# A change to a kernel

A Trainium2 kernel in raw Bass. Each change is traced through the code before it is run; then its result is given, and at the end why.

## The inputs

From the reference program:

~~~python
D_MODEL = 1024
BATCH = 1
SEQ = 256
DEPTH = 2
DEC_BATCH = 8
DEC_SEQ = 8
PAST_LEN = 1024
PAGE_SIZE = 128
D_MIX = D_MODEL
D_A = D_MIX // 2
H_A = 4
DV_A = D_A // H_A
DQK_A = DV_A // 2
D_B = D_MIX - D_A
H_B = 4
DK_B = D_B // H_B
DV_B = D_B // H_B
CONV_W = 4
CHUNK = 64
Q_BLOCK = 128
D_FF = 2816
N_EXPERTS = 8
TOP_K = 2
D_FF_E = 2816
ALPHA = (2 * DEPTH) ** 0.25
BETA_INIT = (8 * DEPTH) ** -0.25
LN_EPS = 1e-5
N_DENSE = (DEPTH + 1) // 2
N_MOE = DEPTH // 2
A_Q = 2 * H_A * DQK_A
A_K = 2 * H_A * DQK_A
A_V = H_A * DV_A
B_QKV = 3 * D_B
B_BETA = H_B
B_DECAY = H_B
B_GATE = D_B
D_IN = A_Q + A_K + A_V + B_QKV + B_BETA + B_DECAY + B_GATE
SPLIT_IDX = (A_Q, A_Q + A_K, A_Q + A_K + A_V, A_Q + A_K + A_V + B_QKV,
             A_Q + A_K + A_V + B_QKV + B_BETA, A_Q + A_K + A_V + B_QKV + B_BETA + B_DECAY)
kernel_name = 'hymba_diffattn_gdn_deepnorm_adaln_step'
~~~

The reference program's inputs, by name, type and shape:

~~~text
x_prompt: float32 [1, 256, 1024]
x_sample: float32 [8, 8, 1024]
cache_k: float32 [2, 80, 128, 4, 128]
cache_v: float32 [2, 80, 128, 4, 128]
state_conv: float32 [2, 8, 3, 1536]
state_delta: float32 [2, 8, 4, 128, 128]
page_table: int32 [8, 8]
c_prompt: float32 [1, 1024]
c_sample: float32 [8, 1024]
w_in: float32 [2, 1024, 3592]
w_out: float32 [2, 1024, 1024]
lam_params: float32 [2, 4, 64]
subln_a: float32 [2, 128]
conv_w: float32 [2, 4, 1536]
a_log: float32 [2, 4]
dt_bias: float32 [2, 4]
norm_b: float32 [2, 128]
ada_w: float32 [2, 1024, 6144]
ada_b: float32 [2, 6144]
ln1_g: float32 [2, 1024]
ln1_b: float32 [2, 1024]
ln2_g: float32 [2, 1024]
ln2_b: float32 [2, 1024]
dense_w_up: float32 [1, 1024, 5632]
dense_w_down: float32 [1, 2816, 1024]
moe_router: float32 [1, 1024, 8]
moe_router_b: float32 [1, 8]
moe_w_up: float32 [1, 8, 1024, 5632]
moe_w_down: float32 [1, 8, 2816, 1024]
~~~

## The kernel

This version passes the check below. Parts that the changes do not touch are left out, as marked.

~~~python
from contextlib import ExitStack
import math
import numpy as np
import concourse.bass as bass
from concourse import mybir
ALU = mybir.AluOpType
ACT = mybir.ActivationFunctionType
AX = mybir.AxisListType
F32 = mybir.dt.float32
I32 = mybir.dt.int32
P = 128
D = 1024
KT = D // P
# ... lines 14 to 16 left out
NS = NSEQ * DSEQ
# ... lines 18 to 27 left out
NE = 8
# ... lines 29 to 37 left out
TILES = [(0, 128), (128, 128), (256, 64)]
# ... lines 39 to 55 left out
C_ID, C_TRI, C_TRIS, C_SAME, C_LEV = 0, 128, 256, 320, 384
# ... lines 57 to 74 left out
XN = 512
# ... lines 76 to 80 left out
PARTS = [[(64, 2, 0, 0), (32, 4, 64, 64)], [(64, 2, 128, 0), (32, 4, 96, 64)]]
# ... lines 82 to 102 left out
def constant_tables():
# ... lines 104 to 110 left out
    for n, s in enumerate(LEVELS):
# ... lines 112 to 154 left out
def trunk_kernel(nc, x_p, x_s, cache_k, cache_v, st_conv, st_delta, ptab, c_p, c_s, w_in, w_out, lam_p,
# ... lines 156 to 158 left out
    with ExitStack() as ctx:
# ... lines 160 to 163 left out
        ps = ctx.enter_context(nc.psum_tensor("ps", [P, 8, 512], F32))
# ... lines 165 to 194 left out
        C = sb("C", [P, NC])
        onesm = sb("onesm", [P, P])
# ... lines 197 to 201 left out
        wr = sb("wr", [P, KT + 3, NE])
        small = sb("small", [P, 128])
        route = sb("route", [P, 3, 3, NE + 1])
        cls = sb("cls", [P, NE], I32)
        order = sb("order", [P, NE], I32)
# ... lines 207 to 209 left out
        brb = sb("brb", [P, NE])
# ... lines 211 to 252 left out
        hrow = cut(3 * D).rearrange("p (a n) -> p a n", a=3)
# ... lines 254 to 256 left out
        Sel, SelG = [cut(3 * XN).rearrange("p (a t) -> p a t", a=3) for _ in range(2)]
# ... lines 258 to 260 left out
        yout = hrow
# ... lines 262 to 271 left out
        tri = C[:, C_TRI:C_TRI + P]
# ... lines 273 to 379 left out
        s_hrT = sem("h_rows_psum")
        s_hr = sem("h_rows")
        s_sel = sem("experts_chosen")
        s_pos = sem("slots_counted")
        s_route = sem("routing_ready")
        s_tab2 = sem("late_tables_loaded")
        s_prep = sem("selection_ready")
# ... lines 387 to 401 left out
        s_fa = sem("expert_summed")
# ... lines 403 to 430 left out
        def by_code(eng, i, code):
            c = eng.value_load(cls[0:1, i:i + 1], min_val=0, max_val=8)
            leaves = LAYOUTS[i]
            def chain(k):
                if k == len(leaves) - 1:
                    code(leaves[k])
                    return
                with eng.If(c < k + 1):
                    code(leaves[k])
                with eng.Else():
                    chain(k + 1)
            chain(0)
# ... lines 443 to 445 left out
        def tables(sp):
# ... lines 447 to 458 left out
            for n, v in enumerate((ln1_g, ln1_b, ln2_g, ln2_b)):
# ... lines 460 to 462 left out
        def late_tables(sp):
# ... lines 464 to 474 left out
            ld_late(brb[:], m_rb[0:1, :].to_broadcast([P, NE]))
        N_TABLES, N_LATE = 16 * 15, 16 * 11
        @block.sync
        def _(sp):
# ... lines 479 to 492 left out
            def mlp(w_up, w_dn, pos, e=0):
# ... lines 494 to 497 left out
                for d in range(4):
                    for n, (f0, nf) in enumerate(DN_ROWS):
# ... lines 500 to 505 left out
            for l in range(DEPTH):
# ... lines 507 to 527 left out
                def v_pages(s):
                    numbers = [sp.value_load(pt_sb[0:1, bass.ds(s * NPG + p, 1)], min_val=0, max_val=NPOOL - 1) for p in range(NPG)]
                    for p, pg in enumerate(numbers):
# ... lines 531 to 543 left out
                else:
                    sp.wait_ge(s_route, 1)
                    for i, ranks in enumerate(STAGES):
                        ids = [sp.value_load(order[0:1, r:r + 1], min_val=0, max_val=NE - 1) for r in ranks]
                        ups = [mw_up[0, bass.ds(e, 1)].rearrange("o a b -> (o a) b") for e in ids]
                        dns = [mw_dn[0, bass.ds(e, 1)].rearrange("o a b -> (o a) b") for e in ids]
# ... lines 550 to 588 left out
        def _(pool):
            nc.gpsimd.memset(onesm[:], 1.0).then_inc(s_ones, 1)
# ... lines 591 to 602 left out
            for l in range(DEPTH):
# ... lines 604 to 607 left out
                def pages(s):
                    numbers = [pool.value_load(pt_sb[0:1, bass.ds(s * NPG + p, 1)], min_val=0, max_val=NPOOL - 1) for p in range(NPG)]
                    for p, pg in enumerate(numbers):
# ... lines 611 to 620 left out
                for p, pg in enumerate(numbers):
# ... lines 622 to 639 left out
            nc.gpsimd.memset(mixT[:], 0.0).then_inc(s_fa, KT)
            pool.wait_ge(s_fa, KT)
            pool.wait_ge(s_out, 16 * 8 * DEPTH)
            nc.gpsimd.memset(hrow[64:P, 2, :], 0.0).then_inc(s_hr, 1)
# ... lines 644 to 649 left out
        def _(pe):
# ... lines 651 to 670 left out
            def fill(n, b):
                for _ in range(n):
                    mm(ps[:, b, 0:P], onesm[:], mean1[:], start=True, stop=True)
            def two_tiles(w, b, rhs, n=NTOK, nk=KT, first=True, last=True):
                for o in range(2):
                    for k in range(nk):
                        m = mm(ps[:, b + o, 0:n], w[:, k, o * P:(o + 1) * P], rhs[:, k, 0:n],
                               start=(first and k == 0), stop=(last and k == nk - 1))
                return m
            def narrow(w, b, m=None):
                for k in range(KT):
                    g = 32 * (k % 4)
                    if m is not None:
                        h_block(m, k)
                    i = mm(ps[g:g + 32, b, 0:NTOK], w[:, k:k + 4, :].rearrange("p k n -> p (k n)"), hT[:, k, :],
                           start=(k < 4), stop=(k >= 4))
                i.then_inc(s_nar, 1)
            def narrow_rows(n, b):
                pe.wait_ge(s_narc, n + 1)
                for t, (c0, nt) in enumerate(TILES):
                    m = mm(ps[0:nt, b, 8 * t:8 * t + 8], lnv[:, c0:c0 + nt], C[:, C_GRP:C_GRP + 8], start=True, stop=True)
                return m
            def h_block(m, k):
                pe.wait_ge(s_h, KT * m + k + 1)
                pe.wait_ge(s_hs, 4 * m + k // 2 + 1)
            def first_tiles(w, b, m):
                for k in range(KT):
                    h_block(m, k)
                    for o in range(2):
                        i = mm(ps[:, b + o, 0:NTOK], w[:, k, o * P:(o + 1) * P], hT[:, k, :], start=(k == 0), stop=(k == KT - 1))
                return i
            def up(pos, e, nff, rhs, n):
                for j in range(UP):
                    b = 4 * (j % 2)
                    if j >= 2:
                        pe.wait_ge(s_ff, nff + j - 1)
                    w = take(pos + 2 * j, e)
                    (two_tiles(w, b, rhs, n) if j else first_tiles(w, b, 1)).then_inc(s_chunk, 1)
                    w = take(pos + 2 * j + 1, e)
                    two_tiles(w, b + 2, rhs, n).then_inc(s_chunk, 1)
                pe.wait_ge(s_ff, nff + UP)
            def dense():
                up(POS_MLP[0], 0, 0, hT, NTOK)
                for d in range(4):
                    for i, (f0, nf) in enumerate(DN_ROWS):
                        w = take(POS_MLP[0] + 2 * UP + 3 * d + i)
                        for o in range(2):
                            for k in range(nf):
                                m = mm(ps[:, 2 * d + o, 0:NTOK], w[:, k, o * P:(o + 1) * P], ff[:, f0 + k, :],
                                       start=(i == 0 and k == 0), stop=(i == 2 and k == nf - 1))
                        m.then_inc(s_chunk, 1 + (MLP_POS - MLP_CH if d == 3 and i == 2 else 0))
                    if d:
                        ln_mean(3, (2 * d - 2, 2 * d - 1))
            def take_moe(i, p, nk, W):
                pe.wait_ge(*moe_full(i, p))
# ... lines 726 to 735 stand in the diff
                n = segs[0][1]
                c, part, q = j // 4, j // 2 % 2, j % 2
                W = BGROUPS[c][1]
                if q == 0 and n <= 256:
                    if part == 0:
                        pe.wait_ge(s_bs, 6 * i + c)
                    else:
                        pe.wait_ge(s_bf, 6 * i + c)
                elif q == 0:
                    if part == 0:
                        pe.wait_ge(s_bf, 6 * i + c)
                    else:
                        pe.wait_ge(s_bs, 6 * i + c + 1)
                w = take_moe(i, up_turn(0, j), 4, W)
                for kk in range(4):
                    k = 4 * q + kk
                    if j < 2:
                        pe.wait_ge(s_xe, KT * i + max(k + 1, 2 if n <= 256 else 4))
                    for t in range(W // P):
                        if n <= 256:
                            m = mm(ps[:, 2 * part + t // 2, 256 * (t % 2):256 * (t % 2) + n], w[:, kk, t * P:(t + 1) * P], XEs[i][:, k, 0:n],
                                   start=(k == 0 and t % 2 == 0), stop=(k == KT - 1 and t % 2 == 1))
                        else:
                            for h in range(2):
                                m = mm(ps[:, 2 * h + t // 2, 256 * (t % 2):256 * (t % 2) + n // 2], w[:, kk, t * P:(t + 1) * P],
                                       XEs[i][:, k, n // 2 * h:n // 2 * (h + 1)],
                                       start=(k == 0 and t % 2 == 0), stop=(k == KT - 1 and t % 2 == 1))
                m.then_inc(s_chunk, 1)
            def small_up(segs, j, i):
                g, j = j // 8, j % 24
                c0, M = segs[1 + g // 3]
                G = groups_of(M)
                c, part, q = j // 8, j // 4 % 2, j % 4
                W = GROUPS[c][1]
                if q == 0:
                    pe.wait_ge(s_sf, 6 * i + g)
                w = take_moe(i, up_turn(1, 24 * (g // 3) + j), 2, W)
                for kk in range(2):
                    k = 2 * q + kk
                    if j == 0 and kk == 0:
                        pe.wait_ge(s_xe, KT * (i + 1))
                    x = XEs[i][:, k, c0:c0 + M]
                    if G == 1:
                        for t in range(W // P):
                            m = mm(ps[:, 4 + 2 * part + t // 4, (t % 4) * P:(t % 4) * P + M], w[:, kk, t * P:(t + 1) * P], x,
                                   start=(k == 0 and t % 4 == 0), stop=(k == KT - 1 and (t % 4 == 3 or t == W // P - 1)))
                    else:
                        m = columns_up(4 + part, M, G, c, k, x, w[:, kk, :])
                m.then_inc(s_chunk, 1)
            def columns_up(bank, M, G, c, k, x, w):
                W = GROUPS[c][1]
                if G == 4 and c == 2:
                    for r in range(2):
                        for g in range(4 - 2 * r):
                            m = mm(ps[M * g:M * (g + 1), bank, P * r:P * (r + 1)], x, w[:, 512 * r + P * g:512 * r + P * (g + 1)],
# ... lines 791 to 812 left out
            def down_big(segs, d, i):
# ... lines 814 to 816 left out
                for ff_ in range(nf):
# ... lines 818 to 823 left out
                    for r, (r0, nr) in enumerate(TILES):
# ... lines 825 to 833 left out
            def down_small(segs, d, i):
                e, d = d // 12, d % 12
                M = segs[1 + e][1]
# ... lines 837 to 853 left out
            def turn_rows(segs, i):
# ... lines 855 to 859 left out
                for r, nr in enumerate((P, segs[0][1] - P)):
# ... lines 861 to 908 left out
            def two_experts(segs, i):
                n_act, n_dve = 2 * i, 3 * i
                pack(segs, i)
                for x in range(2):
                    c0, n = segs[x]
                    for j in range(0, 24, 2):
# ... lines 915 to 927 left out
                        if n == 96:
                            for M, G, t0, _ in PARTS[x]:
                                for h in range(2):
# ... lines 931 to 933 left out
                                    for kk in range(2):
                                        k = 2 * (q + h) + kk
                                        m = columns_up(2 * part + (G == 4), M, G, c, k, XEs[i][:, k, t0:t0 + M], w[:, kk, :])
# ... lines 937 to 983 left out
                fill(10, 7)
# ... lines 985 to 995 left out
            fill(24, 7)
            pe.wait_ge(s_tab, N_TABLES)
            pe.wait_ge(s_ones, 10)
            for b, n in enumerate((100, 96, 64, 72)):
                m = tr(ps[:, 0, b * P:b * P + n], vrow[0:n, b, :], ident[0:n, 0:n])
            m.then_inc(s_vecT, 1)
            for k in range(KT):
                if k >= 4:
                    pe.wait_ge(s_lnin, k - 3)
                for t, (c0, nt) in enumerate(TILES):
# ... lines 1006 to 1027 left out
            for l in range(DEPTH):
# ... lines 1029 to 1036 left out
                fill(10, 3)
# ... lines 1038 to 1048 left out
                def value_rows(c, w, t):
                    c0, nt = TILES[t]
# ... lines 1051 to 1057 left out
                def l2_sums(b):
# ... lines 1059 to 1063 left out
                    for o in range(2):
                        m = mm(ps[:, 6 + o, 0:NTOK], onesm[:], ctmp[:, o, :], start=True, stop=True)
# ... lines 1066 to 1077 left out
                for t, (c0, nt) in enumerate(TILES):
# ... lines 1079 to 1105 left out
                for u, (h, qt) in enumerate(units):
# ... lines 1107 to 1220 left out
                fill(12, 7)
                pe.wait_ge(s_bt, l + 1)
                pe.wait_ge(s_l2d, 4 * (l + 1))
                def prepare(T):
                    c0, nt = TILES[T]
                    triT, same = tri, onesm[:]
# ... lines 1227 to 1245 left out
                def levels(tiles):
                    nt, w = P, len(tiles)
                    for v in range(7):
                        for x, T in enumerate(tiles):
                            i0 = 17 * l + w * v + x
                            LM_, X_ = c3(PREP[T][8], nt), c3(PREP[T][9], nt)
                            if v == 0:
                                X_ = ident.rearrange("p (o t) -> p o t", o=1).to_broadcast([P, H, P])
                                if x == 1:
                                    fill(16, 7)
# ... lines 1256 to 1263 left out
                        if 1 <= v <= H:
# ... lines 1265 to 1268 left out
                            mm(ps[:, 4 + g % 2, 0:NTOK], onesm[:], ctmp[:, g % 2, :], start=True, stop=True).then_inc(s_os, 1)
                        for x, T in enumerate(tiles if v else ()):
# ... lines 1271 to 1322 left out
                def prompt_right(T):
                    c0, nt = TILES[T]
# ... lines 1325 to 1329 left out
                def turn_right(T):
                    nt = TILES[T][1]
# ... lines 1332 to 1335 left out
                def new_values(T):
                    nt = TILES[T][1]
# ... lines 1338 to 1355 left out
                def norm_sum(T, b):
                    n = H * TILES[T][1]
                    pe.wait_ge(s_goq, 3 * l + T + 1)
                    mm(ps[:, b, 0:n], onesm[:], sG[:, 0:n], start=True, stop=True).then_inc(s_gos, 1)
                def meanwhile(ks, n):
# ... lines 1361 to 1363 left out
                    if l or not ks:
                        fill(n, 6)
                def all_outputs():
# ... lines 1367 to 1404 left out
                    m.then_inc(s_gR, 1)
                    sample_level(2, 1)
                    turn_right(2)
                    sample_level(2, 2)
                    if l == 0:
                        ada_turn(1, 0, 7)
                    new_values(2)
                    fill(2, 1)
                    n = 3 * l + 2
                    pe.wait_ge(s_gv, n + 1)
                    for h in range(H):
                        m = mm(ps[:, 4, h * P:h * P + NS], c3(vn, P)[0:NS, h, :], c3(QK2, NS)[0:NS, h, :], start=True, stop=True)
                    m.then_inc(s_gO, 1)
                    for h in range(H):
                        if h == 2:
                            if l == 0:
                                pe.wait_ge(*mods(1))
                            norm_sum(2, 7)
                        pe.wait_ge(s_gkm, H * l + h + 1)
                        if h >= 2:
                            pe.wait_ge(s_gSc, 34 * l + 2 + 8 * (h - 1))
                        for s in range(NSEQ):
                            m = mm(ps[:, (5, 2)[h % 2] + s // 4, (s % 4) * P:(s % 4 + 1) * P],
                                   kdm[h % 2][s // 4][:, (s % 4) * P:(s % 4 + 1) * P],
                                   c3(vn, P)[:, h, :], start=True, stop=True)
                        m.then_inc(s_gS, 1)
                prepare(0)
                fill(20, 7)
                pe.wait_ge(s_lm, 17 * l + 1)
                pe.wait_ge(s_gkd, 3 * l + 1)
                prepare(1)
                levels((0, 1))
                pe.wait_ge(s_g2c, 17 * l + 14)
                all_outputs()
                fill(10, 0)
                pe.wait_ge(s_mB, 3 * (l + 1))
                pe.wait_ge(s_mA, H * (l + 1))
                for c in range(4):
                    if c == 1:
                        pe.wait_ge(s_gSc, 34 * l + 34)
                    w = take(POS_WO[l] + c)
                    two_tiles(w, 2 * c, mixT).then_inc(s_chunk, 1)
                    if c:
                        ln_mean(4 * l + 1, (2 * c - 2, 2 * c - 1))
                ln(4 * l + 1, 6)
                ln(4 * l + 2)
                fill(10, 3)
                if l == 0:
                    dense()
                else:
                    narrow(wr, 7, 2 * l + 1)
                    narrow_rows(DEPTH, 6).then_inc(s_rt, 1)
                    def token_rows(t):
                        c0, nt = TILES[t]
                        for k in range(KT):
# ... lines 1460 to 1477 stand in the diff
                        by_code(pe, i, lambda segs: (three_experts if i < 2 else two_experts)(segs, i))
                ln(4 * l + 3, 6 if l == 0 else 0)
            for k in range(KT):
                pe.wait_ge(s_lnin, KT * 8 + k + 1)
                for t, (c0, nt) in enumerate(TILES):
                    m = tr(ps[0:nt, 2 * t + k // 4, (k % 4) * P:(k % 4 + 1) * P], xT[:, k, c0:c0 + nt], ident)
                if k % 4 == 3:
                    m.then_inc(s_yT, 1)
        @block.scalar
        def _(act):
            A = nc.scalar.activation
            link = Chain(act, s_ca)
            def ln_exp_table():
                nc.scalar.preload_act_table_set("natural_log_exp_and_others")
            def ln_stats(n):
                for p in range(4):
                    act.wait_ge(s_xc, 4 * n + p + 1)
                    A(sq[:, 2 * p:2 * p + 2, :], xc[:, 2 * p:2 * p + 2, :], ACT.Square).then_inc(s_sq, 1)
                act.wait_ge(s_mean, 2 * n + 2)
                link(A(lnv[:], ps[:, 1, 0:NTOK], ACT.Ln, bias=cols[:, 0:1]))
                A(rstd[:, 0, :], lnv[:], ACT.Exp, scale=-0.5).then_inc(s_rstd, 1)
            def ln_mod(n, l, half):
                if n > 0:
                    ln_stats(n)
                act.wait_ge(*mods(l, half))
                for k in range(KT):
                    act.wait_ge(s_xn, 4 * n + k // 2 + 1)
                    A(hT[:, k, 0:SEQ], xc[:, k, 0:SEQ], ACT.Identity, scale=mod[:, l, 24 * half + 8 + k, 0:1],
                      bias=mod[:, l, 24 * half + k, 0:1]).then_inc(s_h, 1)
            def ln_post(n, l, half):
                ln_stats(n)
                for k in range(KT):
                    act.wait_ge(s_xn, 4 * n + k // 2 + 1)
                    c = 32 * half + 8 * l + k
                    A(xT[:, k, :], xc[:, k, :], ACT.Identity, scale=vecT[:, 2, c:c + 1],
                      bias=vecT[:, 2, c + 16:c + 17]).then_inc(s_lnin, 1)
            def rinv(out, psum, scale, bias, last):
                act.wait_ge(*last)
                link(A(lnv[:, 0:psum.shape[-1]], psum, ACT.Ln, scale=scale, bias=cols[:, 1:2]))
                return A(out, lnv[:, 0:psum.shape[-1]], ACT.Exp, scale=-0.5, **({"bias": bias} if bias is not None else {}))
            act.wait_ge(s_vecT, 1)
            act.wait_ge(s_ones, 10)
            cps = ps[:, 0, 3 * P:3 * P + 72]
            A(vecT[:, 0, 0:100], ps[:, 0, 0:100], ACT.Copy).then_inc(s_vec, 1)
            A(vecT[:, 1, 0:96], ps[:, 0, P:P + 96], ACT.Copy).then_inc(s_vec, 1)
            A(vecT[:, 2, 0:64], ps[:, 0, 2 * P:2 * P + 64], ACT.Copy).then_inc(s_vec, 1)
            link(A(siluC[:, :, 0:1], cps[:, 0:8].rearrange("p (k o) -> p k o", o=1), ACT.Silu))
            A(siluC[:, :, 1:9], cps[:, 8:72].rearrange("p (s k) -> p k s", k=8), ACT.Silu).then_inc(s_vec, 1)
            ln_exp_table()
            def mod_rows(l, q, bank):
                act.wait_ge(s_chunk, ada_pos(l, q, KT - 1) + 1)
                if l or q:
                    act.wait_ge(s_adT, 3 * l + q)
                A(mrow, ps[:, bank, :], ACT.Copy).then_inc(s_adE, 1)
            ln_stats(0)
            for l in range(DEPTH):
# ... lines 1534 to 1669 left out
                def decays(T):
                    c0, nt = TILES[T]
# ... lines 1672 to 1679 left out
                def decayed_keys(T):
                    nt = TILES[T][1]
# ... lines 1682 to 1690 left out
                def levels(tiles):
                    for v in range(1, 7):
                        for x, T in enumerate(tiles):
# ... lines 1694 to 1702 left out
                def right_rows(T):
                    nt = TILES[T][1]
# ... lines 1705 to 1710 left out
                def value_rows(T):
                    nt = TILES[T][1]
                    act.wait_ge(s_gV, 3 * l + T + 1)
                    A(vn[0:nt, :], ps[0:nt, 3 if T == 2 else 1, :], ACT.Copy).then_inc(s_gv, 1)
                def out_squares(T):
                    nt = TILES[T][1]
# ... lines 1717 to 1725 left out
                def out_rstd(T):
                    n = H * TILES[T][1]
# ... lines 1728 to 1766 left out
                def pack(segs, i):
                    N = columns(segs)
                    for k in range(KT):
                        act.wait_ge(s_xeT, KT * i + k + 1)
                        A(XEs[i][:, k, 0:N], ps[:, k, 0:N], ACT.Copy).then_inc(s_xe, 1)
# ... lines 1772 to 1796 left out
                def silu_small(segs, g, i):
                    M = segs[1 + g // 3][1]
# ... lines 1799 to 1808 left out
                def turn_small(segs, g, i):
                    M = segs[1 + g // 3][1]
# ... lines 1811 to 1840 left out
                def two_experts(segs, i):
                    pack(segs, i)
                    for x in range(2):
# ... lines 1844 to 1864 left out
                        if n == 96:
                            M, G, t0, _ = PARTS[x][0]
                            for g in range(G):
                                m = A(frow[t0 % P:t0 % P + M, t0 // P, 512 * g:512 * (g + 1)], ps[M * g:M * (g + 1), 4, :], ACT.Copy)
                        elif n == P:
                            m = A(frow[:, x, 0:512], ps[:, 4, :], ACT.Copy)
                        else:
                            r0, nr, b = TALL[x][0]
                            t0 = segs[x][0] + r0
                            m = A(frow[t0 % P:t0 % P + nr, t0 // P, :].rearrange("p (b n) -> p b n", b=2), ps[0:nr, b:b + 2, :], ACT.Copy)
# ... lines 1875 to 1885 left out
                else:
                    act.wait_ge(s_out, 16 * 8 * DEPTH)
                    for t, (c0, nt) in enumerate(TILES):
                        act.wait_ge(s_hrT, t + 1)
                        A(hrow[0:nt, t, :].rearrange("p (a n) -> p a n", a=2), ps[0:nt, 2 * t:2 * t + 2, :], ACT.Copy).then_inc(s_hr, 1)
                    act.wait_ge(s_rtm, 1)
                    A(small[:, 72:96], small[:, 72:96], ACT.Exp).then_inc(s_rte, 1)
                    act.wait_ge(s_route, 2)
                    for i in range(N_ST):
                        by_code(act, i, lambda segs: (three_experts if i < 2 else two_experts)(segs, i))
# ... lines 1896 to 1901 left out
        def _(dve):
# ... lines 1903 to 1965 left out
            for l in range(DEPTH):
# ... lines 1967 to 2014 left out
                def value_copies(c):
                    dve.wait_ge(s_chunk, POS_VO[l] + c + 1)
                    for t, (c0, nt) in enumerate(TILES):
# ... lines 2018 to 2114 left out
                def level_mask(T, v):
                    nt = TILES[T][1]
# ... lines 2117 to 2121 left out
                def decay_sums(T):
                    c0, nt = TILES[T]
# ... lines 2124 to 2138 left out
                def first_masks(T):
                    c0, nt = TILES[T]
                    n = 3 * l + T
                    Gb_, bbs_, QK_, XT_, qd_, kd_, DT_, LT_, LM_, X_, PP_ = PREP[T]
                    mask = (C[0:nt, C_TRIS:C_TRIS + nt] if T == 2 else tri).rearrange("p (o t) -> p o t", o=1).to_broadcast([nt, H, nt])
# ... lines 2144 to 2157 left out
                def level_update(T, v, lev, i0, i1):
                    nt = TILES[T][1]
# ... lines 2160 to 2174 left out
                def levels(tiles):
                    for v in range(7):
                        for x, T in enumerate(tiles):
# ... lines 2178 to 2182 left out
                def right_side(T):
                    c0, nt = TILES[T]
# ... lines 2185 to 2202 left out
                def mix(T):
                    c0, nt = TILES[T]
# ... lines 2205 to 2216 left out
                                                ALU.mult)
                        m.then_inc(s_gkm, 1)
                    dve.wait_ge(s_gR, 3 * l + 3)
                    dve.wait_ge(s_gkd, 3 * l + 3)
                    masked_keys(0)
                    masked_keys(1)
                    dve.wait_ge(s_gO, 3 * l + 3)
                    V.tensor_tensor(c3(oG, nt), c3(ps[:, 4, :], nt), c3(qd2, nt), ALU.add).then_inc(s_goa, 1)
                    if l == 0:
                        mod_add(1, 0, 7)
                    for h in range(H):
                        dve.wait_ge(s_gS, 6 * l + 3 + h)
                        for s in range(NSEQ):
                            V.scalar_tensor_tensor(out=Ss[:, s, h, :], in0=Ss[:, s, h, :], scalar=c3(Gb2, nt)[:, h, 8 * s + 7:8 * s + 8],
                                                   in1=ps[:, (5, 2)[h % 2] + s // 4, (s % 4) * P:(s % 4 + 1) * P], op0=ALU.mult, op1=ALU.add
                                                   ).then_inc(s_gSc, 1)
                        if h + 2 < H:
                            masked_keys(h + 2)
                        if h == 1:
                            mix(2)
                prepare(0)
                prepare(1)
                dve.wait_ge(s_out, 16 * (8 * l + 6))
                levels((0, 1))
                right_side(0)
                decay_sums(2)
                prompt_state(0)
                right_side(1)
                first_masks(2)
                kT = pB[:, 4:8, SEQ:NTOK]
                dve.wait_ge(s_g2c, 17 * l + 14)
                V.memset(kqp[:, :, NSEQ:NSEQ + 1, :], 0.0)
                for h in range(H):
                    V.tensor_copy(kqp[:, h, 0:NSEQ, 0:8], kT[:, h, :].rearrange("p (s t) -> p s t", t=DSEQ))
                    m = V.tensor_copy(kqp[:, h, 0:NSEQ, 8:16], c3(qd2, NS)[:, h, :].rearrange("p (s t) -> p s t", t=DSEQ))
                m.then_inc(s_kq, 1)
                mix(0)
                sample_level(0)
                prompt_state(1)
                sample_level(1)
                mix(1)
                right_side(2)
                sample_level(2)
                sample_states()
                for c in range(4):
                    dve.wait_ge(s_chunk, POS_WO[l] + c + 1)
                    if c == 0:
                        dve.wait_ge(s_xa, 2 * l + 1)
                    residual(ps[:, 2 * c:2 * c + 2, :], 2 * c, l, 0)
                ln(4 * l + 1)
                ln_mod(4 * l + 2, l, 1)
                dve.wait_ge(s_xa, 2 * l + 2)
                def swiglu(pos, e, n0, n, js):
                    for j in js:
                        dve.wait_ge(s_sil, n0 + j + 1)
# ... lines 2272 to 2278 stand in the diff
                    if segs[0][1] == 200:
                        V.memset(table[:, :, 200:224], 0.0)
                    for t in range(3):
# ... lines 2282 to 2293 stand in the diff
                    dve.wait_ge(s_bs, 6 * i + c + 1)
                    dve.wait_ge(*moe_done(i, up_turn(0, 4 * c + 3)))
                    if n <= 256:
                        m = V.tensor_tensor(ff[:, 4 * c:4 * c + nt, 0:n], silB[:, 0:nt, 0:n],
                                            ps[:, 2:2 + nt // 2, :].rearrange("p b (u n) -> p (b u) n", u=2)[:, :, 0:n], ALU.mult)
                    else:
                        for h in range(2):
                            t = slice(n // 2 * h, n // 2 * (h + 1))
                            m = V.tensor_tensor(ff[:, 4 * c:4 * c + nt, t], silB[:, 0:nt, t],
                                                ps[:, 2 * h:2 * h + nt // 2, :].rearrange("p b (u n) -> p (b u) n", u=2)[:, :, 0:n // 2], ALU.mult)
                    m.then_inc(s_bf, 1)
                def ff_columns(dst, gate, bank, G, c):
                    if G == 4 and c == 2:
                        V.tensor_tensor(dst[:, 0:P], gate[:, 0:P], ps[:, bank, 0:P], ALU.mult)
                        return V.tensor_tensor(dst[0:64, P:2 * P], gate[0:64, P:2 * P], ps[0:64, bank, P:2 * P], ALU.mult)
                    n = GROUPS[c][1] // G
                    return V.tensor_tensor(dst[:, 0:n], gate[:, 0:n], ps[:, bank, 0:n], ALU.mult)
                def ff_small(segs, g, i):
                    M = segs[1 + g // 3][1]
                    G, c = groups_of(M), g % 3
                    dve.wait_ge(s_ss, 6 * i + g + 1)
                    dve.wait_ge(*moe_done(i, up_turn(1, 8 * g + 7)))
                    if G == 1:
                        nt = GROUPS[c][1] // P
                        dst = stores[g // 3][:, 8 * c:8 * c + nt, 0:M]
                        m = V.tensor_tensor(dst, dst, ps[:, 6:8, :].rearrange("p b (u n) -> p (b u) n", u=4)[:, 0:nt, 0:M], ALU.mult)
                    else:
                        m = ff_columns(ffr, silS, 5, G, c)
                    m.then_inc(s_sf, 1)
                def small_rows(segs, e, i):
                    c0, M = segs[1 + e]
                    G = groups_of(M)
                    dve.wait_ge(*moe_done(i, down_turn(1, 12 * e + 11)))
                    for b, d, at, n in row_pieces(c0, M):
                        if G == 1:
                            m = V.tensor_copy(frow[d:d + n, b, :].rearrange("p (b n) -> p b n", b=2), ps[at:at + n, 6:8, :])
                        else:
                            w = D // G
                            for g in range(G):
                                m = V.tensor_copy(frow[d:d + n, b, w * g:w * (g + 1)], ps[M * g + at:M * g + at + n, 7, 0:w])
                    return m
                def three_experts(segs, i, ids):
                    select(segs, ids, SelG, 1).then_inc(s_prepg, 1)
                    for c in range(6):
                        ff_big(segs, c, i)
                        ff_small(segs, c, i)
                    small_rows(segs, 0, i).then_inc(s_fb, 1)
                    dve.wait_ge(*moe_done(i, down_turn(0, 11)))
                    if segs[0][1] <= 256:
                        V.tensor_copy(yT[:, 4:8, 0:segs[0][1]], ps[:, 2:4, :].rearrange("p b (u n) -> p (b u) n", u=2)[:, :, 0:segs[0][1]]).then_inc(s_fb, 1)
                        small_rows(segs, 1, i)
                        dve.wait_ge(s_tr, i + 1)
                        V.tensor_copy(frow[0:segs[0][1] - P, 1, :].rearrange("p (b n) -> p b n", b=2), ps[0:segs[0][1] - P, 2:4, :]).then_inc(s_fb, 1)
                    else:
                        for r, (r0, nr) in enumerate(TILES):
# ... lines 2349 to 2351 left out
                def two_experts(segs, i, ids):
                    select(segs, ids, SelG, 1).then_inc(s_prepg, 1)
                    for x in range(2):
# ... lines 2355 to 2370 left out
                        dve.wait_ge(*moe_done(i, SIDE * x + 35))
                        if n == 96:
                            M, G, t0, _ = PARTS[x][1]
                            for g in range(G):
                                m = V.tensor_copy(frow[t0 % P:t0 % P + M, t0 // P, 256 * g:256 * (g + 1)], ps[M * g:M * (g + 1), 5, 0:256])
                        elif n == P:
                            m = V.tensor_copy(frow[:, x, 512:1024], ps[:, 5, :])
                        else:
                            r0, nr, b = TALL[x][1]
                            t0 = segs[x][0] + r0
                            m = V.tensor_copy(frow[t0 % P:t0 % P + nr, t0 // P, :].rearrange("p (b n) -> p b n", b=2), ps[0:nr, b:b + 2, :])
                        m.then_inc(s_fb, 1)
                def stage(i):
                    if i == N_ST - 1:
                        for d in range(4):
                            dve.wait_ge(s_fa, KT * i + 2 * d + 2)
                            residual(mixT[:, 2 * d:2 * d + 2, :], 2 * d, l, 1, False)
                    if i + 1 < N_ST:
                        dve.wait_ge(s_xeT, KT * (i + 1))
                        prepare_stage(i + 1)
                    ids = ranked(i)
                    by_code(dve, i, lambda segs: (three_experts if i < 2 else two_experts)(segs, i, ids))
                    for k in range(KT if i < N_ST - 1 else 0):
                        dve.wait_ge(s_cb, KT * i + k + 1)
                        dve.wait_ge(s_fa, KT * (i + 1))
                        V.tensor_tensor(mixT[:, k, :], mixT[:, k, :], ps[:, k, 0:NTOK], ALU.add).then_inc(s_fa, 1)
                if l == 0:
                    swiglu(POS_MLP[0], 0, 0, NTOK, range(UP))
                    for d in range(4):
                        dve.wait_ge(s_chunk, POS_MLP[0] + 2 * UP + 3 * d + 3)
                        residual(ps[:, 2 * d:2 * d + 2, :], 2 * d, l, 1)
                else:
                    V.memset(route[:], 0.0)
                    V.memset(small[:, 64:96], 0.0)
                    dve.wait_ge(s_nar, DEPTH + 1)
                    V.tensor_copy(lnv[:], ps[:, 7, 0:NTOK]).then_inc(s_narc, 1)
                    dve.wait_ge(s_narc, DEPTH + 1)
                    dve.wait_ge(s_rt, 1)
                    lg = small[:, 72:96].rearrange("p (t e) -> p t e", e=8)
                    V.tensor_tensor(lg[:, 0:2, :], ps[:, 6, 0:16].rearrange("p (t e) -> p t e", e=8),
                                    brb[:].rearrange("p (o e) -> p o e", o=1).to_broadcast([P, 2, 8]), ALU.add)
                    link(V.tensor_tensor(small[0:NS, 88:96], ps[0:NS, 6, 16:24], brb[0:NS, :], ALU.add))
                    sel = route[:, 0, :, 0:NE]
                    pw3 = ctmp[:, 0, 0:192].rearrange("p (t i j) -> p t i j", t=3, i=8)
                    pw4 = ctmp[:, 1, 0:192].rearrange("p (t i j) -> p t i j", t=3, i=8)
                    low = C[:, C_LOW:C_LOW + 64]
                    lj = small[:, 72:96].rearrange("p (t o e) -> p t o e", t=3, o=1).to_broadcast([P, 3, 8, 8])
                    li = small[:, 72:96].rearrange("p (t e o) -> p t e o", t=3, o=1).to_broadcast([P, 3, 8, 8])
                    V.tensor_tensor(pw3, lj, li, ALU.is_equal)
                    link(V.tensor_tensor(pw4, lj, li, ALU.is_gt))
                    link(V.tensor_tensor(pw3, pw3, low.rearrange("p (o i j) -> p o i j", o=1, i=8).to_broadcast([P, 3, 8, 8]), ALU.mult))
                    link(V.tensor_tensor(pw3, pw3, pw4, ALU.add))
                    link(V.tensor_reduce(sel, pw3, AX.X, ALU.add))
                    V.tensor_scalar(sel, sel, 2.0, None, ALU.is_lt).then_inc(s_sel, 1)
                    dve.wait_ge(s_sel, 1)
                    link(V.tensor_reduce(small[:, 64:67], lg, AX.X, ALU.max))
# ... lines 2427 to 2433 stand in the diff
                    worth = ctmp[:, 0, 64:64 + 17 * 8].rearrange("p (i j) -> p i j", j=8)
                    cnt = small[:, 0:8].rearrange("p (o e) -> p o e", o=1).to_broadcast([P, 8, 8])
                    cnt9 = small[:, 0:8].rearrange("p (o e) -> p o e", o=1).to_broadcast([P, 9, 8])
                    own = small[:, 0:8].rearrange("p (e o) -> p e o", o=1).to_broadcast([P, 8, 8])
                    V.tensor_tensor(pw, cnt, own, ALU.is_equal)
                    link(V.tensor_tensor(pw2, cnt, own, ALU.is_gt))
# ... lines 2440 to 2447 stand in the diff
                    link(V.tensor_tensor(pick, rank, place, ALU.is_equal))
                    V.tensor_tensor(worth[:, 0:8, :], pick[:, 0:8, :], number, ALU.mult)
                    link(V.tensor_tensor(worth[:, 8:17, :], pick[:, 8:17, :], cnt9, ALU.mult))
                    link(V.tensor_reduce(small[:, 16:33], worth, AX.X, ALU.add))
                    V.tensor_scalar(order[:], small[:, 16:24], -1.0, None, ALU.add).then_inc(s_route, 1)
                    link(V.tensor_tensor(small[:, 33:42], small[:, 24:33], C[:, C_LIM:C_LIM + 9], ALU.is_gt))
# ... lines 2454 to 2459 stand in the diff
                    prepare_stage(0)
                    dve.wait_ge(s_rte, 1)
                    link(V.tensor_tensor(lg, lg, sel, ALU.mult))
                    link(V.tensor_reduce(small[:, 64:67], lg, AX.X, ALU.add))
                    link(V.reciprocal(small[:, 64:67], small[:, 64:67]))
                    link(V.tensor_tensor(route[:, 1, :, 0:NE], lg, mx, ALU.mult))
                    for i in range(N_ST):
                        stage(i)
                    for d in range(4):
                        dve.wait_ge(s_cb, KT * (N_ST - 1) + 2 * d + 2)
                        residual(ps[:, 2 * d:2 * d + 2, :], 2 * d, l, 1)
                ln(4 * l + 3)
            dve.wait_ge(s_yT, 1)
            for t, (c0, nt) in enumerate(TILES):
                V.tensor_copy(yout[0:nt, t, 0:512], ps[0:nt, 2 * t, :]).then_inc(s_yd, 1)
            dve.wait_ge(s_yT, 2)
            V.tensor_copy(yout[:, 1, 512:], ps[:, 3, :]).then_inc(s_yd, 1)
_INS = ['x_prompt', 'x_sample', 'cache_k', 'cache_v', 'state_conv', 'state_delta', 'page_table', 'c_prompt', 'c_sample',
        'w_in', 'w_out', 'lam_params', 'subln_a', 'conv_w', 'a_log', 'dt_bias', 'norm_b', 'ada_w', 'ada_b',
        'ln1_g', 'ln1_b', 'ln2_g', 'ln2_b', 'dense_w_up', 'dense_w_down', 'moe_router', 'moe_router_b', 'moe_w_up', 'moe_w_down']
_OUTS = [(1, SEQ, D), (NSEQ, DSEQ, D), (DEPTH, 1, SEQ, H, P), (DEPTH, 1, SEQ, H, P), (DEPTH, 1, 3, 1536), (DEPTH, 1, H, P, P),
         (DEPTH, NSEQ, DSEQ, H, P), (DEPTH, NSEQ, DSEQ, H, P), (DEPTH, NSEQ, 3, 1536), (DEPTH, NSEQ, H, P, P)]
def kernel(**inputs):
    import concourse.bacc as _bacc
    from concourse.bass_utils import run_bass_kernel_spmd as _run
    nc = _bacc.Bacc("TRN2", target_bir_lowering=False, num_devices=1)
    arrays, args = {}, []
    host = [(n, np.ascontiguousarray(inputs[n])) for n in _INS]
    host += list(zip(("table_c", "table_dp", "table_ds", "table_dn"), constant_tables()))
    for name, a in host:
        arrays[f"in_{name}_dram"] = a
        args.append(nc.dram_tensor(f"in_{name}_dram", a.shape, mybir.dt.from_np(a.dtype), kind="ExternalInput").ap())
    for i, shape in enumerate(_OUTS):
        args.append(nc.dram_tensor(f"out_{i}_dram", shape, F32, kind="ExternalOutput").ap())
    trunk_kernel(nc, *args)
    r = _run(nc, [arrays], core_ids=[0])
    return tuple(r.results[0][f"out_{i}_dram"] for i in range(len(_OUTS)))
~~~

## The check

Each version is built for the chip and then run in the instruction-level simulator with its race detector on. The run must end, and the outputs must be finite and agree with the reference within bounds. A version can fail by a data race, a semaphore race, a deadlock, NaN or inf, wrong values, a read of memory that it has not written, or a refusal by the build. The simulator fills memory that was never written with NaN and refuses most reads of bytes that still belong to an earlier tile.

## Change 1, to the kernel above

~~~diff
--- before.py
+++ after.py
@@ -726,10 +726,18 @@
                 return moe_slot(i, p, nk, W)
             def pack(segs, i):
                 N = columns(segs)
-                pe.wait_ge(s_prep, i + 1)
+                t0 = 0
+                if i == 0:
+                    pe.wait_ge(s_fa, KT)
+                    for t0 in range(2):
+                        pe.wait_ge(s_prep, t0 + 1)
+                        for k in range(KT):
+                            mm(ps[:, k, 0:N], hrow[:, t0, k * P:(k + 1) * P], Sel[:, t0, 0:N], start=(t0 == 0), stop=False)
+                    t0 = 2
+                pe.wait_ge(s_prep, i + 3)
                 for k in range(KT):
                     pe.wait_ge(s_fa, KT * i + k + 1)
-                    for t in range(3):
+                    for t in range(t0, 3):
                         m = mm(ps[:, k, 0:N], hrow[:, t, k * P:(k + 1) * P], Sel[:, t, 0:N], start=(t == 0), stop=(t == 2))
                     m.then_inc(s_xeT, 1)
             def big_up(segs, j, i):
@@ -1460,18 +1468,20 @@
                             m = tr(ps[0:nt, 2 * t + k // 4, (k % 4) * P:(k % 4 + 1) * P], hT[:, k, c0:c0 + nt], ident)
                         m.then_inc(s_hrT, 1)
                     token_rows(0)
+                    fill(9, 5)
                     pe.wait_ge(s_sel, 1)
+                    for u, (c0, nu) in enumerate(TILES):
+                        m = mm(ps[:, 6, 24:32], onesm[0:nu, :], route[0:nu, 0, u, 0:NE], start=(u == 0), stop=(u == 2))
+                    m.then_inc(s_pos, 1)
                     for t, (c0, nt) in enumerate(TILES):
                         for u in range(t + 1):
                             nu = TILES[u][1]
-                            mm(ps[0:nt, 7, 8 * t:8 * t + 8], onesm[0:nu, 0:nt] if u < t else tri[0:nt, 0:nt], route[0:nu, 0, u, 0:NE],
-                               start=(u == 0), stop=(u == t))
-                    for u, (c0, nu) in enumerate(TILES):
-                        m = mm(ps[:, 7, 24:32], onesm[0:nu, :], route[0:nu, 0, u, 0:NE], start=(u == 0), stop=(u == 2))
+                            m = mm(ps[0:nt, 7, 8 * t:8 * t + 8], onesm[0:nu, 0:nt] if u < t else tri[0:nt, 0:nt], route[0:nu, 0, u, 0:NE],
+                                   start=(u == 0), stop=(u == t))
                     m.then_inc(s_pos, 1)
                     token_rows(1)
                     token_rows(2)
-                    fill(20, 6)
+                    fill(20, 5)
                     pe.wait_ge(s_hr, 4)
                     pe.wait_ge(s_route, 2)
                     for i in range(N_ST):
@@ -2272,7 +2282,7 @@
                         dve.wait_ge(s_chunk, pos + 2 * j + 2 + e * MLP_POS)
                         b = 4 * (j % 2) + 2
                         V.tensor_tensor(ff[:, 2 * j:2 * j + 2, 0:n], sil[:, j % 2, :, 0:n], ps[:, b:b + 2, 0:n], ALU.mult).then_inc(s_ff, 1)
-                def select(segs, ids, table, what):
+                def select(segs, ids, table, what, tiles=False):
                     N = columns(segs)
                     if what and N % P:
                         V.memset(table[:, :, N:P * blocks_of(segs)], 0.0)
@@ -2282,12 +2292,14 @@
                         for (c0, n), e in zip(segs, ids):
                             col = lambda w: route[:, w, t, bass.ds(e, 1)]
                             m = V.tensor_scalar(table[:, t, c0:c0 + n], C[:, C_IOTA:C_IOTA + n], col(2), col(what), ALU.is_equal, ALU.mult)
+                        if tiles and t < 2:
+                            m.then_inc(s_prep, 1)
                     return m
                 def ranked(i):
                     return [dve.value_load(order[0:1, r:r + 1], min_val=0, max_val=NE - 1) for r in STAGES[i]]
                 def prepare_stage(i):
                     ids = ranked(i)
-                    by_code(dve, i, lambda segs: select(segs, ids, Sel, 0).then_inc(s_prep, 1))
+                    by_code(dve, i, lambda segs: select(segs, ids, Sel, 0, i == 0).then_inc(s_prep, 1))
                 def ff_big(segs, c, i):
                     n = segs[0][1]
                     nt = BGROUPS[c][1] // P
@@ -2427,7 +2439,7 @@
                     mx = small[:, 64:67].rearrange("p (t o) -> p t o", o=1).to_broadcast([P, 3, 8])
                     V.tensor_tensor(lg, lg, mx, ALU.subtract).then_inc(s_rtm, 1)
                     dve.wait_ge(s_pos, 1)
-                    link(V.tensor_copy(small[:, 0:8], ps[:, 7, 24:32]))
+                    link(V.tensor_copy(small[:, 0:8], ps[:, 6, 24:32]))
                     pw = ctmp[:, 0, 0:64].rearrange("p (i j) -> p i j", i=8)
                     pw2 = ctmp[:, 1, 0:64].rearrange("p (i j) -> p i j", i=8)
                     pick = ctmp[:, 1, 64:64 + 17 * 8].rearrange("p (i j) -> p i j", j=8)
@@ -2440,8 +2452,6 @@
                     link(V.tensor_tensor(pw, pw, low.rearrange("p (i j) -> p i j", i=8), ALU.mult))
                     link(V.tensor_tensor(pw, pw, pw2, ALU.add))
                     link(V.tensor_reduce(small[:, 8:16], pw, AX.X, ALU.add))
-                    V.tensor_copy(route[:, 2, 0:2, 0:NE], ps[:, 7, 0:16].rearrange("p (t e) -> p t e", e=8))
-                    V.tensor_copy(route[0:NS, 2, 2, 0:NE], ps[0:NS, 7, 16:24])
                     rank = small[:, 8:16].rearrange("p (o e) -> p o e", o=1).to_broadcast([P, 17, 8])
                     place = C[:, C_QV:C_QV + 17].rearrange("p (q o) -> p q o", o=1).to_broadcast([P, 17, 8])
                     number = C[:, C_IOTA:C_IOTA + 8].rearrange("p (o e) -> p o e", o=1).to_broadcast([P, 8, 8])
@@ -2454,6 +2464,9 @@
                     link(V.tensor_tensor(small[:, 33:42], small[:, 33:42], C[:, C_ADD:C_ADD + 9], ALU.mult))
                     link(V.tensor_reduce(small[:, 48:51], small[:, 33:42].rearrange("p (i j) -> p i j", i=N_ST), AX.X, ALU.add))
                     V.tensor_copy(cls[:, 0:N_ST], small[:, 48:51]).then_inc(s_route, 1)
+                    dve.wait_ge(s_pos, 2)
+                    V.tensor_copy(route[:, 2, 0:2, 0:NE], ps[:, 7, 0:16].rearrange("p (t e) -> p t e", e=8))
+                    link(V.tensor_copy(route[0:NS, 2, 2, 0:NE], ps[0:NS, 7, 16:24]))
                     dve.wait_ge(s_out, 16 * 8 * DEPTH)
                     dve.wait_ge(s_fa, KT)
                     dve.wait_ge(s_route, 2)
~~~

### Trace

1. The diff, hunk by hunk.
   - PE `pack`: for `i == 0`, tiles 0 and 1 go into banks 0-7 early, each behind `s_prep` 1 and 2. The final wait becomes `s_prep >= i + 3`, and the last loop runs `range(t0, 3)`.
   - PE routing: adds `fill(9, 5)`. The expert counts move to bank 6 columns 24:32 and go first, with their own `s_pos` increment. The prefix counts stay in bank 7 with a second increment. `fill(20, 6)` becomes `fill(20, 5)`.
   - DVE `select`: new `tiles` flag and an `s_prep` increment after tiles 0 and 1.
   - DVE `prepare_stage`: passes `i == 0`.
   - DVE: the count copy reads bank 6 instead of bank 7.
   - DVE: the two copies into `route[:, 2, ...]` are removed from their place.
   - DVE: the same copies reappear after the `cls` copy, behind `s_pos >= 2`, the second one under `link`.

2. `s_prep` counts. For stage 0, `select` loops over t = 0, 1, 2. Tiles 0 and 1 increment inside the loop, and the caller's `.then_inc(s_prep, 1)` falls on tile 2's last instruction, which gives 3. Stages 1 and later add one each, so stage i ends at i + 3. PE waits 1, 2 and 3 at stage 0, and 4 at stage 1. All increments come from DVE in a fixed sequence. Each `by_code` leaf runs the same code, so the count does not depend on the leaf. The counts agree.

3. Does accumulation in `pack` stay right? At i = 0 and t0 = 0 the eight matmuls have `start=True`, one per bank k = 0..7. At t0 = 1 they have `start=False`. Then `t0 = 2` and the last loop runs only t = 2, with `start=False, stop=True`. One group is open per bank, and no other matmul stands between those loops in the printed code. For i > 0, `t0 = 0` gives the old three-tile loop. The Trainium skill's PSUM page says a matmul without `first_mm` adds where the bit is set, so all three tiles sum. The `s_fa` waits at i = 0 need at most KT, already met by the pool memset of `mixT`.

4. Are the operands of the early matmuls written? `hrow` tiles 0, 1 and 2 come from ACT, and rows 64:128 of tile 2 from the pool memset, four `s_hr` increments in all. PE waits `s_hr >= 4` before `by_code`. `Sel` tile t is covered by `s_prep >= t + 1`. The memset of columns 200:224, where `segs[0][1] == 200`, is issued before the tile loop on DVE, ahead of the increment. Nothing is read early here.

5. The counts in bank 6. The logits were in bank 6 columns 0:24, and DVE reads them in the `lg` adds, the last under `link`, long before `V.tensor_scalar(sel, ...).then_inc(s_sel, 1)`. PE waits `s_sel >= 1` before it writes columns 24:32. The `start=True` clears bits only, and the logits are no longer needed. DVE waits `s_pos >= 1` before reading 24:32. While DVE reads bank 6, PE goes on in bank 7 and then in banks 2-5. No collision in bank 6 follows from that, and the fill no longer targets it.

6. Bank 7. `V.tensor_copy(lnv[:], ps[:, 7, 0:NTOK]).then_inc(s_narc, 1)` finishes before `narrow_rows` passes its wait, so PE's prefix writes come after that read. The later DVE reads stand behind `s_pos >= 2`. PE next writes bank 7 in `pack` at k = 7, after `s_prep >= 1`, which DVE raises after the linked second copy. The move keeps write and read apart.

7. The moved copies and `route`. `route` is memset whole beforehand. The copies now come before `prepare_stage(0)`, whose `select` reads `col(2)`. The first copy has no `link` of its own, but the linked copy follows it on DVE, whose queue the Trainium skill's PSUM page calls strict FIFO. `select` comes later still, behind three more waits. The `cls` and `order` values are loaded elsewhere behind `s_route`, and do not depend on `route[:, 2]`.

8. `fill(9, 5)` after `token_rows(0)`. `token_rows(t)` writes `ps[0:nt, 2 * t + k // 4, ...]`, so t = 0 uses banks 0 and 1. Bank 5 last held the output projection for c = 2, read by DVE's `residual`, and PE has since passed `h_block` waits on normalised data of the following layer norms. Bank 5 is free at that point, and `token_rows(2)` writes it afterwards on the same engine. This fill closes.

9. `fill(20, 5)` after `token_rows(2)`. Which banks are live then? For t = 2, `TILES[2] = (256, 64)`: k = 0..3 go to `ps[0:64, 4, ...]` and k = 4..7 to `ps[0:64, 5, ...]`. The value for k = 4 sits in bank 5 columns 0:128. `m.then_inc(s_hrT, 1)` then raises `s_hrT` to 3.

10. The reader is ACT: `act.wait_ge(s_hrT, t + 1)` followed by `A(hrow[0:nt, t, :]..., ps[0:nt, 2 * t:2 * t + 2, :], ACT.Copy).then_inc(s_hr, 1)`. For t = 2 it reads banks 4 and 5 whole on partitions 0:64, once `s_hrT` is 3.

11. Does any wait hold the fill until ACT has read? The PE sequence is `token_rows(1)`, `token_rows(2)`, `fill(20, 5)`, and only then `pe.wait_ge(s_hr, 4)`. `fill` holds no wait: it is `mm(ps[:, b, 0:P], onesm[:], mean1[:], start=True, stop=True)`, twenty times, here into `ps[:, 5, 0:128]`. The only wait that covers ACT's third copy comes after the fill. The earlier `s_sel` and `s_hrT` relations say nothing about that read.

12. So PE's write of bank 5, partitions 0:128, columns 0:128 is unordered with ACT's read of bank 5, partitions 0:64. The same bytes are involved, not just the bank. If the read starts with the third increment, it runs alongside the fills. If it starts later, it takes fill results in place of the k = 4 transposes. The PSUM page states that a TensorE write beside a ScalarE read in one bank and quadrant raises a collision and is not arbitrated. Before the change the fill went to bank 6, where ACT had no read.

13. Weighing. The `s_prep` renumbering, the split accumulation and the bank 6 and bank 7 moves close. The retargeted second fill has no ordering edge against the `hrow` copy of tile 2 on any schedule, so the race detector should report it; wrong `hrow` values would be a consequence. The forecast is a failure by a data race on PSUM bank 5 between PE's fill and ACT's copy.

Verdict before the run: it fails with a data race (chance of passing: 3 in 100).

### Result

The version failed with a data race.

~~~text
PsumBankConflict: PSUM bank conflict (core 0): Activation READ(ps) and the earlier PE WRITE(ps) both use PSUM bank 5, partitions 0-31, and nothing orders them: the earlier instruction is PE instruction #4467 and engine Activation is only synchronized with PE instructions through #4457.
Prior Instruction I-8923 :  PE Matmult out=[dt.float32@ps_set+2560:[[4096, 128], [1, 128]]] in=[dt.float32@mean1_set:[[128, 128], [1, 128]], dt.float32@onesm_set:[[128, 128], [1, 128]]] start_tensor_calc=True stop_tensor_calc=True tile_size=(128, 128) tile_position=(0, 0) 
Current Instruction I-24659 : ACT Activation wait:S[h_rows_psum]>=3 out=[dt.float32@region_set+2048:[[12544, 64], [1, 1024]]] in=[dt.float32@ps_set+2048:[[4096, 64], [1, 1024]], 0, 1, 0] func=ActivationFunctionType.Copy  update:S[h_rows]++1
~~~

## Trying a fix

Steps 11 and 12 found it. PE's I-8923 writes at ps+2560, bank 5, from `fill(20, 5)`; ACT's I-24659, waiting only `h_rows_psum` >= 3, reads banks 4 and 5. Bank 6 suits the fill once `s_route` 1 shows DVE has copied the counts.

~~~diff
--- before.py
+++ after.py
@@ -1482,5 +1482,6 @@
                     token_rows(1)
                     token_rows(2)
-                    fill(20, 5)
+                    pe.wait_ge(s_route, 1)
+                    fill(20, 6)
                     pe.wait_ge(s_hr, 4)
                     pe.wait_ge(s_route, 2)
~~~

ACT never reads bank 6 here. DVE's count copy from it is linked and precedes the `order` write that raises `s_route` to 1, so the fill follows that read. The second `s_route` increment comes later on DVE, so the count is sound. DVE reaches the first one after `s_pos` 1, which PE has already queued, so no cycle forms. The remaining risk is a hidden fault in the split `pack` or a left-out waiter on `s_prep`. Chance of passing: 89 in 100.

The patched version passed the check.

The passing run confirms that the fill in bank 6 behind `s_route` 1 meets no reader; the patched version was not run on a chip. The patch cures the fault. It gives up the bank 5 target and the fill's overlap with DVE's ranking up to the `order` write. Keeping `fill(20, 5)` but placing it before `token_rows(2)` looks open too, untested. That the count copy is complete by then rests on the increment of the `order` write, which comes later on DVE.

## Why change 1 failed

The deciding rule is that PE may not write a PSUM bank and 32-partition quadrant while another engine may still read or write there. The Trainium skill's PSUM page says such an overlap of TensorE write and ScalarE read collides without arbitration and can spoil the read. Before the change the fill used bank 6, whose logits DVE had read before `s_sel`, while the counts lay in bank 7. On a chip, a copy after the fill would take fill results (not run).

The trace in hindsight. The forecast before the change was run was right. Steps 9 to 12 decided it: they have the engine pair and the bank that the message names, and step 11 shows that no wait stands between the third increment of `s_hrT` and the fill. Step 8's "Bank 5 last held the output projection for c = 2" rests on left-out `ln` lines. Step 7 rests on `link`, whose body is left out, and on queue order for the unlinked first copy. The patched version keeps the `s_prep` renumbering, the moved counts and copies and `fill(9, 5)`, so the simulator objects to none of them; that settles nothing about the chip.

To carry over. When a dummy matmul fill is moved to another PSUM bank, list which other engines may still read or write the quadrants of that bank that the fill writes, at that point in the PE stream, and check that a wait covering each of those accesses stands before the fill.
